# A change to a kernel

A Trainium2 kernel in Tile. Each change is traced through the code before it is run; then its result is given, and at the end why.

## The inputs

From the reference program:

~~~python
D_MODEL = 1024
BATCH = 1
SEQ = 512
DEPTH = 2
MEM_LEN = 256
HEAD_DIM = 64
N_SB_HEADS = 8
N_FOX_HEADS = 8
N_MEM_HEADS = 4
MEM_HEAD_DIM = 128
SB_W = N_SB_HEADS * HEAD_DIM
FOX_W = N_FOX_HEADS * HEAD_DIM
MEM_W = N_MEM_HEADS * MEM_HEAD_DIM
N_BRANCH = 3
IN_W = 3 * SB_W + 3 * FOX_W + N_FOX_HEADS + MEM_W
D_FF = ((8 * D_MODEL // 3 + 127) // 128) * 128
Q_BLOCK = 128
RMS_EPS = 1e-6
kernel_name = 'hybrid_sb_fox_mem_macaron'
_drawn_inputs = setup_inputs
def setup_inputs(seed: int = 0) -> dict:
    key = jax.random.key(seed)
    ks = jax.random.split(key, 32)
    L = DEPTH
    def w(k, shape, fan_in):
        return jax.random.normal(k, shape, jnp.float32) * (fan_in ** -0.5)
    def gain(k, shape):
        return 1.0 + 0.05 * jax.random.normal(k, shape, jnp.float32)
    return {
        'x': jax.random.normal(ks[0], (BATCH, SEQ, D_MODEL), jnp.float32),
        'mem': jax.random.normal(ks[1], (BATCH, MEM_LEN, D_MODEL), jnp.float32),
        'ffn1_pre_g': gain(ks[2], (L, D_MODEL)),
        'ffn1_post_g': gain(ks[3], (L, D_MODEL)),
        'ffn1_w_gate': w(ks[4], (L, D_MODEL, D_FF), D_MODEL),
        'ffn1_w_up': w(ks[5], (L, D_MODEL, D_FF), D_MODEL),
        'ffn1_w_down': w(ks[6], (L, D_FF, D_MODEL), D_FF),
        'mix_pre_g': gain(ks[7], (L, D_MODEL)),
        'mix_post_g': gain(ks[8], (L, D_MODEL)),
        'w_in': w(ks[9], (L, D_MODEL, IN_W), D_MODEL),
        'b_forget': 2.0 + 0.5 * jax.random.normal(ks[10], (L, N_FOX_HEADS), jnp.float32),
        'mem_norm_g': gain(ks[11], (D_MODEL,)),
        'w_mem_kv': w(ks[12], (L, D_MODEL, 2 * MEM_W), D_MODEL),
        'w_gate': w(ks[13], (L, D_MODEL, N_BRANCH * D_MODEL), D_MODEL),
        'b_gate': 0.02 * jax.random.normal(ks[14], (L, N_BRANCH * D_MODEL), jnp.float32),
        'w_br_sb': w(ks[15], (L, SB_W, D_MODEL), SB_W),
        'w_br_fox': w(ks[16], (L, FOX_W, D_MODEL), FOX_W),
        'w_br_mem': w(ks[17], (L, MEM_W, D_MODEL), MEM_W),
        'w_out': w(ks[18], (L, D_MODEL, D_MODEL), D_MODEL),
        'ffn2_pre_g': gain(ks[19], (L, D_MODEL)),
        'ffn2_post_g': gain(ks[20], (L, D_MODEL)),
        'ffn2_w_gate': w(ks[21], (L, D_MODEL, D_FF), D_MODEL),
        'ffn2_w_up': w(ks[22], (L, D_MODEL, D_FF), D_MODEL),
        'ffn2_w_down': w(ks[23], (L, D_FF, D_MODEL), D_FF),
    }
def setup_inputs(seed=0):
    import zlib
    import numpy as np
    out = dict(_drawn_inputs(seed))
    spreads = {}
    factors = {'mem_norm_g': 5.854, 'b_gate': 7.169}
    for name, (base, spread) in spreads.items():
        noise = np.random.default_rng([zlib.crc32(name.encode()), seed]).standard_normal(out[name].shape)
        drawn = base * np.exp(spread * noise) if base else spread * noise
        out[name] = __import__('jax').numpy.asarray(drawn.astype(out[name].dtype))
    for name, factor in factors.items():
        out[name] = (out[name] * factor).astype(out[name].dtype)
    return out
~~~

## The kernel

This version passes the check below. Parts that the changes do not touch are left out, as marked.

~~~python
import math
from contextlib import ExitStack
import concourse.bass as bass
import concourse.tile as tile
from concourse import mybir
from concourse.masks import make_identity
from concourse._compat import with_exitstack
F32 = mybir.dt.float32
F32R = mybir.dt.float32r
BF16 = mybir.dt.bfloat16
AF = mybir.ActivationFunctionType
ALU = mybir.AluOpType
AX = mybir.AxisListType
PSUM = bass.MemoryType.PSUM
P = 128
EPS = 1e-6
@with_exitstack
def kernel_body(
    ctx: ExitStack,
    tc: tile.TileContext,
    x: bass.AP,
    mem: bass.AP,
# ... lines 23 to 45 left out
):
    nc = tc.nc
    _, S, D = x.shape
    M = mem.shape[1]
    L = w_in.shape[0]
    NT = S // P
    ND = D // P
    MT = M // P
    HD = 64
    NP = 4
    NH = 8
    HEAD_ROWS = ((slice(0, HD), slice(HD, P), 0), (slice(HD, P), slice(0, HD), 1))
    NMH = 4
    FF_CHUNKS = (6, 8, 8)
    TRI = (0, 512, 896, 1152)
    TRIW = 1408
    QLO = (0, 128, 256, 256)
    cst = ctx.enter_context(tc.tile_pool(name="cst", bufs=1))
    sb = ctx.enter_context(tc.tile_pool(name="sb", bufs=1))
    ps = ctx.enter_context(tc.tile_pool(name="ps", bufs=1, space=PSUM))
    nc.scalar.preload_act_table_set("natural_log_exp_and_others")
    ident = cst.tile([P, P], F32, name="ident")
    make_identity(nc, ident)
    ident16 = cst.tile([P, P], BF16, name="ident16")
    mean_w = cst.tile([P, P], F32, name="mean_w")
    nc.vector.memset(mean_w[:], 1.0 / D)
    eps_t = cst.tile([P, 1], F32, name="eps_t")
    nc.vector.memset(eps_t[:], EPS)
    one_t = cst.tile([P, 1], F32, name="one_t")
    nc.vector.memset(one_t[:], 1.0)
    negones = cst.tile([P, P], F32R, name="negones")
    negtri = cst.tile([P, P], F32R, name="negtri")
    causal16 = cst.tile([P, P], BF16, name="causal16")
    strict16 = cst.tile([P, P], BF16, name="strict16")
    sel = cst.tile([104, NH], F32R, name="sel")
    def tmp(name):
        return sb.tile([P, S], F32, tag="f32t", bufs=5, name=name)
    BUFS = {"u": 4, "v": 6, "q": 2, "k": 2, "o": 8, "tri": 2, "raw": 2, "rs": 1, "wh": 4, "wl": 4, "f": 4}
    def stile(shape, tag, name, dt=F32R):
        return sb.tile(shape, dt, tag=tag, bufs=BUFS[tag], name=name)
    def blk(tag, name):
        return stile([P, 2, S], tag, name)
    def pbank(tag, name):
        return ps.tile([P, S], F32, tag=tag, bufs=4, name=name)
    gain_srcs = (ffn1_pre_g, ffn1_post_g, mix_pre_g, mix_post_g, ffn2_pre_g, ffn2_post_g)
    LD = L * ND
    gains = cst.tile([P, 6, L, ND], F32, name="gains")
    memg = cst.tile([P, ND], F32, name="memg")
    nbgate = cst.tile([P, L, 3 * ND], F32, name="nbgate")
    bfor = cst.tile([104, L], F32, name="bfor")
    vec0 = cst.tile([LD, P], F32, name="vec0")
    nc.sync.dma_start(vec0[:], gain_srcs[0].rearrange("l (d p) -> (l d) p", p=P))
    def first_gain():
        pt = pbank("z", "vec0_t")
        nc.tensor.transpose(pt[:, 0:LD], vec0[:], ident[0:LD, 0:LD])
        nc.scalar.copy(gains[:, 0].rearrange("p l d -> p (l d)"), pt[:, 0:LD])
# ... lines 102 to 117 left out
    def more_constants():
        nc.vector.tensor_copy(ident16[:], ident[:])
        t0 = tmp("c0")
        nc.vector.memset(t0[:, :P], -1.0)
        nc.vector.tensor_copy(negones[:], t0[:, :P])
        nc.gpsimd.affine_select(out=t0[:, P:2 * P], in_=t0[:, :P], pattern=[[-1, P]], compare_op=ALU.is_ge,
                                fill=0.0, base=0, channel_multiplier=1)
        nc.vector.tensor_copy(negtri[:], t0[:, P:2 * P])
        nc.vector.memset(t0[:, 2 * P:3 * P], 0.0)
        nc.gpsimd.affine_select(out=t0[:, 3 * P:], in_=t0[:, 2 * P:3 * P], pattern=[[-1, P]], compare_op=ALU.is_ge,
                                fill=-1e30, base=0, channel_multiplier=1)
        nc.vector.tensor_copy(causal16[:], t0[:, 3 * P:])
        nc.gpsimd.affine_select(out=t0[:, 3 * P:], in_=t0[:, 2 * P:3 * P], pattern=[[1, P]], compare_op=ALU.is_gt,
                                fill=-1e30, base=0, channel_multiplier=-1)
        nc.vector.tensor_copy(strict16[:], t0[:, 3 * P:])
        t1 = tmp("c1")
        nc.vector.memset(t1[:104, :8], 0.0)
        for c in (0, 32, 64, 96):
            nc.vector.tensor_scalar(t1[c:c + 8, :8], ident[c:c + 8, c:c + 8], -1.0, None, ALU.mult)
        nc.vector.tensor_copy(sel[:], t1[:104, :8])
        nc.vector.memset(bfor[:], 0.0)
        with nc.allow_non_contiguous_dma(reason="small vectors"):
            for c in (0, 32, 64, 96):
                nc.gpsimd.dma_start(bfor[c:c + 8, :], b_forget.rearrange("l h -> h l"))
    HALVES = (slice(0, S // 2), slice(S // 2, S))
    FULL = slice(0, S)
    def halves_of(c):
        return [h for h in HALVES if c.start <= h.start < c.stop]
    def split(h_ap, l_ap, src, scale=None):
        if scale is None:
            nc.scalar.copy(h_ap, src)
            nc.vector.tensor_tensor(l_ap, src, h_ap.bitcast(F32), ALU.subtract)
        else:
            nc.scalar.activation(h_ap, src, AF.Copy, scale=scale)
            nc.vector.scalar_tensor_tensor(l_ap, src, scale, h_ap.bitcast(F32), ALU.mult, ALU.subtract)
    def log1p_exp(t, z, bias=0.0):
        nc.scalar.activation(t, z, AF.Exp, bias=bias)
        nc.vector.tensor_scalar(t, t, 2.0 ** 62, None, ALU.min)
        nc.scalar.activation(t, t, AF.Ln, bias=one_t[:t.shape[0]])
    def sigmoid_neg(t, z, bias):
        log1p_exp(t, z, bias=bias)
        nc.vector.scalar_tensor_tensor(t, z, bias, t, ALU.add, ALU.max)
        nc.scalar.activation(t, t, AF.Exp, scale=-1.0)
    def mm3(pt, lh, ll, rh, rl, start, stop, free=False):
        nc.tensor.matmul(pt, lh, rh, start=start, stop=False, skip_group_check=free)
        nc.tensor.matmul(pt, lh, rl, start=False, stop=False, skip_group_check=free)
        nc.tensor.matmul(pt, ll, rh, start=False, stop=stop, skip_group_check=free)
    def gemm(pt, units, m, act, ks=None):
        last = sum(un.nk for un in units) - 1
        for un in units:
            for k in range(un.nk):
                kk = un.k0 + k
                if ks is not None and kk not in ks:
                    continue
                c = slice(m * P, (m + 1) * P)
                ah, al = act(kk)
                mm3(pt, un.h[:, k, c], un.l[:, k, c], ah, al, kk == 0, kk == last)
                yield 3 * pt.shape[1] * PE_US
    def pair_act(ts):
        return lambda k, c=FULL: (ts[k // 2][:, k % 2, 0, c], ts[k // 2][:, k % 2, 1, c])
    def list_act(ts):
        return lambda k, c=FULL: (ts[k][:, 0, c], ts[k][:, 1, c])
    PE_US = 1 / 2370.0
    class Unit:
        def __init__(self, src, k0, nk, c0, ncol, name, scale=None):
            self.src, self.k0, self.nk, self.c0, self.ncol, self.name, self.scale = src, k0, nk, c0, ncol, name, scale
            self.h = None
        def load(self):
            if self.h is not None:
                return
            shape = [P, self.nk, self.ncol]
            raw = stile(shape, "raw", "raw_" + self.name, F32)
            nc.sync.dma_start(raw[:], self.src[self.k0 * P:(self.k0 + self.nk) * P, self.c0:self.c0 + self.ncol]
                              .rearrange("(k p) c -> p k c", p=P))
            self.h = stile(shape, "wh", "wh_" + self.name)
            self.l = stile(shape, "wl", "wl_" + self.name)
            split(self.h[:], self.l[:], raw[:], scale=self.scale)
    def wpair(src, ktiles, c0, name, scale=None):
        return [Unit(src, k, min(4, ktiles - k), c0, 256, f"{name}_{k}", scale) for k in range(0, ktiles, 4)]
    class Queue:
        AHEAD = 4
        def __init__(self):
            self.jobs, self.at, self.gen, self.hold = [], 0, None, False
        def add(self, units, run):
            self.jobs.append((units, run))
            return len(self.jobs)
        def step(self, limit):
            while True:
                if self.gen is None:
                    if self.at >= limit:
                        return None
                    for un in self.jobs[self.at][0]:
                        un.load()
                    if not self.hold:
                        self.load_ahead()
                    self.gen = self.jobs[self.at][1]()
                for us_ in self.gen:
                    return us_
                self.gen = None
                self.at += 1
        def load_ahead(self):
            ahead, i = 0, self.at + 1
            while i < len(self.jobs) and ahead < self.AHEAD:
                for un in self.jobs[i][0]:
                    un.load()
                    ahead += 1
                i += 1
            self.hold = False
        def until(self, n):
            while self.step(n) is not None:
                pass
        def weave(self, chain, limit):
            t = 0.0
            for kind, us_ in chain:
                if kind == "pe":
                    t += us_
                    continue
                if kind == "load":
                    self.load_ahead()
                    continue
                ready = t + us_
                while t < ready:
                    dt = self.step(limit)
                    t = ready if dt is None else t + dt
    Q = Queue()
    def newton_rstd(r, nt, ms):
        nc.scalar.activation(r, ms, AF.Ln, bias=eps_t[:])
        nc.scalar.activation(r, r, AF.Exp, scale=-0.5)
        nc.vector.scalar_tensor_tensor(nt, ms, EPS, r, ALU.add, ALU.mult)
        nc.vector.scalar_tensor_tensor(nt, nt, -0.5, r, ALU.mult, ALU.mult)
        nc.vector.scalar_tensor_tensor(r, nt, 1.5, r, ALU.add, ALU.mult)
    class Norm:
        def __init__(self, name, tag=None):
            self.name, self.last = name, {}
            self.acc = stile([P, S], tag, "acc_" + name, F32) if tag else tmp("acc_" + name)
        def square(self, d, src, c):
            if d == 0:
                nc.scalar.square(self.acc[:, c], src)
                return
            sq = tmp(f"sq_{self.name}_{d}_{c.start}")
            nc.scalar.square(sq[:, c], src)
            self.accumulate(d, sq[:, c], c)
        def square2(self, i, src, c):
            n = c.stop - c.start
            sq = tmp(f"sq_{self.name}_{i}_{c.start}")
            s2 = sq[:, :2 * n].rearrange("p (e q) -> p e q", e=2)
            nc.scalar.square(s2, src)
            if i == 0:
                nc.gpsimd.tensor_tensor(self.acc[:, c], s2[:, 0], s2[:, 1], ALU.add)
            else:
                for e in range(2):
                    self.accumulate(2 * i + e, s2[:, e], c)
        def accumulate(self, d, sq, c):
            if d == ND - 1:
                self.last[c.start] = sq
            else:
                nc.gpsimd.tensor_tensor(self.acc[:, c], self.acc[:, c], sq, ALU.add)
        def rstd(self, c):
            pt = pbank("z", f"ms_{self.name}_{c.start}")
            nc.tensor.matmul(pt[:, c], mean_w[:], self.acc[:, c], start=True, stop=False)
            nc.tensor.matmul(pt[:, c], mean_w[:], self.last[c.start], start=False, stop=True)
            r = self.acc[:, c]
            newton_rstd(r, tmp(f"nt_{self.name}_{c.start}")[:, c], pt[:, c])
            return r.unsqueeze(1).broadcast_to([P, 2, c.stop - c.start])
    hT = []
    hsave = nc.dram_tensor("hsave", (ND // 2, P, 2, S), F32, kind="Internal").ap()
    def new_h(name):
        hT[:] = [stile([P, 2, S], "o", f"h{name}_{i}", F32) for i in range(ND // 2)]
    def new_f(name):
        return [stile([P, 2, S], "f", f"{name}_{i}", F32) for i in range(ND // 2)]
    class Sub:
        def __init__(self, name, g_post, g_pre, deferred=False):
            self.name, self.g_post, self.g_pre, self.deferred = name, g_post, g_pre, deferred
            self.us, self.turned = [], {}
        def begin(self):
            self.fs, self.nrm = new_f("f" + self.name), Norm("f" + self.name)
        def gained(self, d, c):
            f = self.fs[d // 2][:, d % 2]
            for h in halves_of(c):
                self.nrm.square(d, f[:, h], h)
            nc.scalar.activation(f[:, c], f[:, c], AF.Copy, scale=self.g_post[:, d:d + 1])
        def alloc(self):
            if not self.us:
                self.nxt = Norm("h" + self.name, "rs" if self.deferred else None)
                self.us = [stile([P, 2, 2, S], "u", f"us_{self.name}_{i}") for i in range(ND // 2)]
        def pre_h(self, i, c):
            for e in range(2):
                nc.scalar.activation(self.us[i][:, e, 0, c], hT[i][:, e, c], AF.Copy,
                                     scale=self.g_pre[:, 2 * i + e:2 * i + e + 1])
        def pre_l(self, i, c):
            for e in range(2):
                nc.vector.scalar_tensor_tensor(self.us[i][:, e, 1, c], hT[i][:, e, c],
                                               self.g_pre[:, 2 * i + e:2 * i + e + 1],
                                               self.us[i][:, e, 0, c].bitcast(F32), ALU.mult, ALU.subtract)
        def residual(self, c):
            r = self.nrm.rstd(c)
            for i in range(ND // 2):
                f, h = self.fs[i][:, :, c], hT[i][:, :, c]
                nc.vector.tensor_tensor(f, f, r, ALU.mult)
                nc.vector.tensor_tensor(h, h, f, ALU.add)
                if self.deferred:
                    self.pre_h(i, c)
                    if i > 0:
                        self.pre_l(i - 1, c)
                else:
                    self.nxt.square2(i, h, c)
                    for e in range(2):
                        nc.scalar.activation(f[:, e], h[:, e], AF.Copy, scale=self.g_pre[:, 2 * i + e:2 * i + e + 1])
            if self.deferred:
                self.pre_l(ND // 2 - 1, c)
                for i in range(ND // 2):
                    self.nxt.square2(i, hT[i][:, :, c], c)
        def normed(self, c):
            r = self.nxt.rstd(c)
            for i in range(ND // 2):
                f = self.fs[i][:, :, c]
                nc.vector.tensor_tensor(f, f, r, ALU.mult)
                split(self.us[i][:, :, 0, c], self.us[i][:, :, 1, c], f)
        def token_h(self):
            self.hs = [stile([P, D], "v", f"hs{t}", F32) for t in range(NT)]
            for t in range(NT):
                for hf in range(2):
                    self.turn(hT, t, hf)
                    (nc.scalar.copy if hf else nc.vector.tensor_copy)(self.hs[t][:, hf * S:(hf + 1) * S], self.turned.pop((t, hf))[:])
                    yield 0.45
        def turn(self, src, t, hf):
            pt = self.turned[t, hf] = pbank("z", f"tt{t}_{hf}")
            for e in range(4):
                nc.tensor.transpose(pt[:, e * P:(e + 1) * P], src[2 * hf + e // 2][:, e % 2, t * P:(t + 1) * P], ident[:])
        def finish(self, c):
            tiles = range(c.start // P, c.stop // P)
            yield ("wait", W_RSTD)
            if c == HALVES[0]:
                for t in tiles:
                    self.turn(self.fs, t, 0)
            n = len(tiles)
            pt = pbank("z", f"ms_out{c.start}")
            for i, t in enumerate(tiles):
                for k, sq in enumerate((self.nrm.acc[:, c], self.nrm.last[c.start])):
                    nc.tensor.matmul(pt[:, i:i + 1], sq[:, i * P:(i + 1) * P], mean_w[:, 0:1],
                                     start=(i == 0 and k == 0), stop=(i == n - 1 and k == 1))
            st = sb.tile([P, 2 * n], F32, tag="st4", bufs=4, name=f"rst{c.start}")
            r, nt = st[:, :n], st[:, n:]
            newton_rstd(r, nt, pt[:, :n])
            for hf in range(2):
                for t in tiles:
                    if (t, hf) not in self.turned:
                        self.turn(self.fs, t, hf)
            yield ("pe", 1.5)
            for hf in range(2):
                for i, t in enumerate(tiles):
                    o = self.hs[t][:, hf * S:(hf + 1) * S]
                    nc.vector.scalar_tensor_tensor(o, self.turned.pop((t, hf))[:], r[:, i:i + 1], o, ALU.mult, ALU.add)
                    nc.sync.dma_start(out[0, t * P:(t + 1) * P, hf * S:(hf + 1) * S], o)
            if c == HALVES[0]:
                yield ("wait", 5.0)
                for t in range(c.stop // P, NT):
                    self.turn(self.fs, t, 0)
                yield ("pe", 0.9)
        def factors(self):
            yield ("wait", W_DF0)
            self.nxt.rstd(HALVES[0])
            yield ("pe", 0.9)
            yield ("wait", W_DF1)
            self.nxt.rstd(HALVES[1])
            yield ("pe", 0.9)
        def chain(self, c):
            self.alloc()
            Q.hold = True
            yield ("wait", W_RSTD)
            self.residual(c)
            yield ("load", 0)
            yield ("pe", 0.9)
            if self.deferred:
                if c == HALVES[0]:
                    yield ("wait", W_DF)
                else:
                    yield from self.factors()
                return
            yield ("wait", W_RES)
            self.normed(c)
            yield ("pe", 0.9)
            yield ("wait", W_U)
    W_DF, W_DF0, W_DF1 = 9.0, 4.0, 12.0
    W_RSTD, W_RES, W_U = 2.0, 8.0, 2.5
    def ffn(l, src, wg, wu, wd, dst, name, aside=None):
        hid, st = {}, {}
        tags = ["q"] * 2 + ["k"] * 2 + ["o"] * 4 + ["v"] * 2
        act = lambda k, c=FULL: pair_act(src.us)(k, c)
        def hidden(f, pg, pu):
            s, r = tmp(f"s{name}_{f}"), src.nxt.acc
            nc.vector.tensor_tensor(s[:], pg[:], r[:], ALU.mult)
            nc.scalar.activation(s[:], s[:], AF.Silu)
            nc.vector.tensor_tensor(s[:], pu[:], s[:], ALU.mult)
            nc.gpsimd.tensor_tensor(s[:], s[:], r[:], ALU.mult)
            hid[f] = blk(tags[f % len(tags)], f"hid{name}_{f}")
            split(hid[f][:, 0], hid[f][:, 1], s[:])
            if f == sum(FF_CHUNKS) - 1:
                tc.keep_in_program_order(nc.scalar.preload_act_table_set("natural_log_exp_and_others"))
        def halved(f, ug, uu, half):
            if half == 0:
                st["p"] = [pbank("mm", f"p{x}{name}_{f + m}") for x in "gu" for m in range(2)]
            c = HALVES[half]
            for i, pt in enumerate(st["p"]):
                yield from gemm(pt[:, c], (ug, uu)[i // 2], i % 2, lambda k: act(k, c))
            if half == 1:
                for m in range(2):
                    hidden(f + m, st["p"][m], st["p"][2 + m])
        def gates(f, ug):
            st[f] = [pbank("mm", f"pg{name}_{f + m}") for m in range(2)]
            for m in range(2):
                yield from gemm(st[f][m][:], ug, m, act)
        def ups(f, uu):
            for m in range(2):
                pu = pbank("mm", f"pu{name}_{f + m}")
                yield from gemm(pu[:], uu, m, act)
                hidden(f + m, st[f][m], pu)
        def down_out(ci, d, pt, c):
            if ci == 0 and d == 0:
                dst.begin()
            f = dst.fs[d // 2][:, d % 2, c]
            if ci == 0:
                nc.scalar.copy(f, pt[:, c])
            else:
                nc.vector.tensor_tensor(f, f, pt[:, c], ALU.add)
            if ci == len(FF_CHUNKS) - 1:
                dst.gained(d, c)
        f0, marks = 0, {}
        for ci, nch in enumerate(FF_CHUNKS):
            for f in range(f0, f0 + nch, 2):
                ug = wpair(wg[l], ND, f * P, f"g{name}_{f}")
                uu = wpair(wu[l], ND, f * P, f"u{name}_{f}")
                if f == 0:
                    marks["first_a"] = Q.add(ug + uu, lambda ug=ug, uu=uu: halved(0, ug, uu, 0))
                    marks["first_b"] = Q.add([], lambda ug=ug, uu=uu: halved(0, ug, uu, 1))
                else:
                    Q.add(ug, lambda f=f, ug=ug: gates(f, ug))
                    Q.add(uu, lambda f=f, uu=uu: ups(f, uu))
            if ci == 0 and name == "a0":
                Q.add([], vectors)
            if aside is not None and ci == len(FF_CHUNKS) - 1:
                Q.add([], aside)
            hact = lambda k, c=FULL, f0=f0: (hid[f0 + k][:, 0, c], hid[f0 + k][:, 1, c])
            down(wd[l, f0 * P:(f0 + nch) * P], nch, hact, lambda d, pt, c, ci=ci: down_out(ci, d, pt, c),
                 f"d{name}_{ci}", marks if ci == len(FF_CHUNKS) - 1 else None)
            f0 += nch
        return marks
    def down(w, ktiles, act, emit, name, marks=None, slow_k=None):
        st = {}
        def group(dp, un):
            for m in range(2):
                d = 2 * dp + m
                pt = pbank("mm", f"p{name}_{d}")
                yield from gemm(pt[:], un, m, act)
                emit(d, pt, FULL)
        def late(uns, half):
            if half == 0:
                st["p"] = [pbank("mm", f"p{name}_{ND // 2 + i}") for i in range(4)]
            c = HALVES[half]
            for i, pt in enumerate(st["p"]):
                yield from gemm(pt[:, c], uns[i // 2], i % 2, lambda k: act(k, c))
                emit(ND // 2 + i, pt, c)
        def slow(uns):
            pts = [pbank("mm", f"p{name}_{i}") for i in range(4)]
            for ks in (range(slow_k), range(slow_k, ktiles)):
                for i, pt in enumerate(pts):
                    yield from gemm(pt[:], uns[i // 2], i % 2, act, ks)
                    if ks.stop == ktiles:
                        emit(i, pt, FULL)
        uns = [wpair(w, ktiles, dp * 256, f"{name}_{dp}") for dp in range(ND // 2)]
        if slow_k is not None:
            Q.add(uns[0] + uns[1], lambda: slow(uns[:2]))
        for dp in range(2 if slow_k is not None else 0, 2 if marks is not None else ND // 2):
            Q.add(uns[dp], lambda dp=dp: group(dp, uns[dp]))
        if marks is not None:
            marks["late_a"] = Q.add(uns[2] + uns[3], lambda: late(uns[2:], 0))
            marks["late_b"] = Q.add([], lambda: late(uns[2:], 1))
    mem_rstd = cst.tile([P, MT, 2], F32, name="mem_rstd")
    def mem_norm(l, mn):
        mn[:] = [stile([P, ND, M], "tri", f"mn{l}_{i}") for i in range(2)]
        raws = []
        for t in range(MT):
            raw = stile([P, D], "v", f"mraw{l}_{t}", F32)
            nc.sync.dma_start(raw[:], mem[0, t * P:(t + 1) * P, :])
            if l == 0:
                ss = mem_rstd[:, t]
                nc.scalar.activation(mn[t][:, 0:D // M], raw[:].rearrange("p (a b) -> p a b", b=M), AF.Square,
                                     accum_out=ss[:, 0:1])
                nc.vector.tensor_scalar(ss[:, 0:1], ss[:, 0:1], 1.0 / D, EPS, ALU.mult, ALU.add)
                nc.scalar.activation(ss[:, 1:2], ss[:, 0:1], AF.Ln)
                nc.scalar.activation(ss[:, 1:2], ss[:, 1:2], AF.Exp, scale=-0.5)
                nc.vector.tensor_scalar(ss[:, 0:1], ss[:, 0:1], ss[:, 1:2], None, ALU.mult)
                nc.vector.tensor_scalar(ss[:, 0:1], ss[:, 0:1], ss[:, 1:2], None, ALU.mult)
                nc.vector.tensor_scalar(ss[:, 0:1], ss[:, 0:1], -0.5, 1.5, ALU.mult, ALU.add)
                nc.vector.tensor_scalar(ss[:, 1:2], ss[:, 1:2], ss[:, 0:1], None, ALU.mult)
            nc.vector.tensor_scalar(raw[:], raw[:], mem_rstd[:, t, 1:2], None, ALU.mult)
            raws.append(raw)
        yield 0.0
        for i in range(ND // 2):
            pt = pbank("z", f"mt{l}_{i}")
            for j in range(2):
                for t in range(MT):
                    nc.tensor.transpose(pt[:, j * M + t * P:j * M + (t + 1) * P],
                                        raws[t][:, (2 * i + j) * P:(2 * i + j + 1) * P], ident[:])
            for j in range(2):
                d = 2 * i + j
                src = pt[:, j * M:(j + 1) * M]
                nc.scalar.activation(mn[0][:, d], src, AF.Copy, scale=memg[:, d:d + 1])
                nc.vector.scalar_tensor_tensor(mn[1][:, d], src, memg[:, d:d + 1],
                                               mn[0][:, d].bitcast(F32), ALU.mult, ALU.subtract)
            yield 0.45
    def mem_kv(l, mn, ks, vs):
        mact = lambda k: (mn[0][:, k], mn[1][:, k])
        def keys(c, un):
            kt = stile([P, 2, 2, M], "v", f"mk{l}_{c}")
            for m in range(2):
                pt = pbank("mm", f"pmk{l}_{c}_{m}")
                yield from gemm(pt[:, :M], un, m, mact)
                split(kt[:, 0, m], kt[:, 1, m], pt[:, :M])
            ks.append(kt)
        def values(c, un):
            vt = stile([P, 2, MT, 256], "v", f"mv{l}_{c}")
            pt = yield from vproj(un, mact, range(MT), f"pmv{l}_{c}")
            split(vt[:, 0].rearrange("p t c -> p (t c)"), vt[:, 1].rearrange("p t c -> p (t c)"), pt[:])
            vs.append(vt)
        for c in range(2):
            un = wpair(w_mem_kv[l], ND, c * 256, f"mk{l}_{c}")
            Q.add(un, lambda c=c, un=un: keys(c, un))
        for c in range(2):
            un = wpair(w_mem_kv[l], ND, 512 + c * 256, f"mv{l}_{c}")
            last = Q.add(un, lambda c=c, un=un: values(c, un))
        return last
# ... lines 550 to 563 left out
    def tri_tile(name):
        t = stile([P, 2, TRIW], "tri", name)
        nc.gpsimd.memset(t[:, :, TRI[3]:TRI[3] + P].bitcast(F32), 0.0)
        return t
    def attend(pv, j, vts, pj, tri, ot, name):
        r, rl, _ = HEAD_ROWS[j]
        for kt in range(NT):
            lo = QLO[kt]
            v = vts[kt // 2][:, 2 * (kt % 2) + pj, 2 * j:2 * j + 2, :].rearrange("p e c -> p (e c)")
            for part in range(2):
                nc.tensor.matmul(pv[:, lo:], v, tri[:, part, TRI[kt]:TRI[kt] + S - lo], start=(kt == 0 and part == 0),
                                 stop=(kt == NT - 1 and part == 1), skip_group_check=True)
        s = tmp("s" + name)
        nc.scalar.copy(s[r], pv[rl])
        nc.vector.tensor_tensor(s[r], pv[r], s[r], ALU.add)
        split(ot[r, 0], ot[r, 1], s[r])
    def stick_head(q, k, vts, pj, j, ot, name):
# ... lines 581 to 603 left out
        yield ("pe", 1.5)
        yield ("wait", W_SB0)
        wt = tri_tile("w" + name)
        for kt in order:
# ... lines 608 to 623 left out
        yield ("pe", 2.0)
        yield ("wait", W_SB1)
        attend(pbank("mm", "pv" + name), j, vts, pj, wt, ot, name)
        yield ("pe", 1.2)
    def fox_head(q, k, vts, pj, j, hd, cs, ot, name):
# ... lines 629 to 631 left out
        for i in range(NT):
# ... lines 633 to 640 left out
            st = sb.tile([P, 2], F32, tag="st", bufs=8, name=f"st{name}_{i}")
# ... lines 642 to 647 left out
        yield ("pe", 2.6)
        yield ("wait", W_FX0)
        tri = tri_tile("pt" + name)
        for kt in range(NT):
# ... lines 652 to 657 left out
        yield ("pe", 1.1)
        yield ("wait", W_FX1)
        attend(pbank("mm", "pv" + name), j, vts, pj, tri, ot, name)
        yield ("pe", 1.2)
    def mem_head(q, ks, vs, hd, ot, name):
        scale = P ** -0.5
        pts = []
        for i2 in range(NT // 2):
# ... lines 666 to 672 left out
            st = sb.tile([P, 4], F32, tag="st4", bufs=4, name=f"st{name}_{i2}")
            p = tmp(f"p{name}_{i2}")
            nc.vector.tensor_reduce(st[:, 0:2], pz[:].rearrange("p (e m) -> p e m", e=2), AX.X, ALU.max, negate=True)
            nc.vector.tensor_scalar(st[:, 0:2], st[:, 0:2], scale, None, ALU.mult)
            for e in range(2):
                c = slice(e * M, (e + 1) * M)
                nc.scalar.activation(p[:, c], pz[:, c], AF.Exp, bias=st[:, e:e + 1], scale=scale,
                                     accum_out=st[:, 2 + e:3 + e])
            nc.vector.reciprocal(st[:, 2:4], st[:, 2:4])
# ... lines 682 to 684 left out
            pts.append(p)
        yield ("pe", 1.3)
        yield ("wait", W_MM0)
        tri = stile([P, 2, TRIW], "tri", "pt" + name)
        for kt in range(MT):
            pt = pbank("z", f"pt{name}_{kt}")
# ... lines 691 to 693 left out
            c = slice(kt * S, (kt + 1) * S)
            split(tri[:, 0, c], tri[:, 1, c], pt[:])
        yield ("pe", 0.9)
        yield ("wait", W_MM1)
        pv = pbank("mm", "pv" + name)
        for kt in range(MT):
            c = slice(kt * S, (kt + 1) * S)
            vc = slice((hd % 2) * P, (hd % 2 + 1) * P)
            v = vs[hd // 2]
            mm3(pv[:], v[:, 0, kt, vc], v[:, 1, kt, vc], tri[:, 0, c], tri[:, 1, c], kt == 0, kt == MT - 1)
        split(ot[:, 0], ot[:, 1], pv[:])
        yield ("pe", 1.3)
    W_SB0, W_SB1 = 7.0, 7.0
    W_FX0, W_FX1 = 6.0, 5.0
    W_MM0, W_MM1 = 4.0, 3.5
    def forget_cumsum(l, act, holder):
        raw = sb.tile([P, ND, NH], F32, tag="wfr", bufs=1, name=f"wfr{l}")
        with nc.allow_non_contiguous_dma(reason="eight columns"):
            nc.sync.dma_start(raw[:], w_in[l, :, 3072:3080].rearrange("(k p) c -> p k c", p=P))
        wf = [stile([P, ND, 104], "v", f"wf{l}_{i}") for i in range(2)]
        for i in range(2):
            nc.vector.memset(wf[i][:].bitcast(F32), 0.0)
        for c in (0, 32, 64, 96):
            split(wf[0][:, :, c:c + 8], wf[1][:, :, c:c + 8], raw[:])
        pt = pbank("mm", f"pfl{l}")
        for k in range(ND):
            mm3(pt[:104], wf[0][:, k], wf[1][:, k], *act(k), k == 0, k == ND - 1)
            yield 3 * S * PE_US
        a, b = tmp(f"fa{l}"), tmp(f"fb{l}")
        nc.vector.tensor_scalar(b[:104], pt[:104], bfor[:, l:l + 1], -1.0, ALU.add, ALU.mult)
        log1p_exp(a[:104], b[:104])
        nc.vector.tensor_tensor(a[:104], b[:104], a[:104], ALU.max)
        nc.vector.tensor_tensor_scan(b[:104], one_t[:104].broadcast_to([104, S]), a[:104], 0.0, ALU.mult, ALU.subtract)
        cs = sb.tile([104, S], F32R, tag="cs", bufs=1, name=f"cs{l}")
        nc.vector.tensor_copy(cs[:], b[:104])
        for c in (32, 96):
            nc.vector.tensor_tensor(cs[c:c + 8], b[c:c + 8], cs[c:c + 8].bitcast(F32), ALU.subtract)
        holder["cs"] = cs
    def mixing(l, src, ks, vs, dst):
        act = lambda k, c=FULL: pair_act(src.us)(k, c)
        st, marks = {}, {}
        def q_mem(uns, half):
            if half == 0:
                st["p"] = [pbank("mm", f"pqm{l}_{i}") for i in range(NMH)]
            c = HALVES[half]
            for i, pt in enumerate(st["p"]):
                yield from gemm(pt[:, c], uns[i // 2], i % 2, lambda k: act(k, c))
            if half == 1:
                st["qm"] = [blk("qk"[i % 2], f"qm{l}_{i}") for i in range(NMH)]
                for i in range(NMH):
                    split(st["qm"][i][:, 0], st["qm"][i][:, 1], st["p"][i][:])
        def v_half(br, c, un):
            for i in range(NT // 2):
                vt = stile([P, 4, 4, HD], "v", f"v{l}_{br}_{c}_{i}")
                st.setdefault(("v", br, c), []).append(vt)
                pt = yield from vproj(un, act, (2 * i, 2 * i + 1), f"pv{l}_{br}_{c}_{i}")
                split(vt[:, :, 0:4:3, :], vt[:, :, 1:3, :], pt[:].rearrange("p (a e c) -> p a e c", a=4, e=2))
        def proj(key, un, scale):
            nm = f"{key[0]}{l}_{key[1]}_{key[2]}"
            pt = pbank("mm", "p" + nm)
            yield from gemm(pt[:], [un], 0, act)
            if key[0] == "q":
                t = st[key] = blk("q", nm)
                for r, ro, j in HEAD_ROWS:
                    split(t[r, j], t[ro, j], pt[r], scale=scale)
            else:
                t = st[key] = stile([P, 3, S], "k", nm)
# ... lines 761 to 763 left out
        def project(br, p):
            base = br * 1536
            if p % 2 == 0:
                un = wpair(w_in[l], ND, base + 1024 + p * P, f"v{l}_{br}_{p}")
                Q.add(un, lambda: v_half(br, p // 2, un))
            for x, off, scale in (("q", 0, 0.125), ("k", 512, None)):
                un1 = Unit(w_in[l], 0, ND, base + off + p * P, P, f"{x}{l}_{br}_{p}")
                marks[br, p] = Q.add([un1], lambda x=x, un1=un1, scale=scale: proj((x, br, p), un1, scale))
# ... lines 772 to 810 left out
        def out_emit(d, pt, c):
            if d == 0:
                dst.begin()
                new_h(f"m{l}")
                for i in range(ND // 2):
                    nc.sync.dma_start(hT[i][:], hsave[i])
            nc.scalar.copy(dst.fs[d // 2][:, d % 2, c], pt[:, c])
            dst.gained(d, c)
        down(w_out[l], ND, lambda k, c=FULL: list_act(st["ms"])(k, c), out_emit, f"wo{l}", marks, slow_k=6)
        def run():
# ... lines 821 to 824 left out
            def mems():
                gens = [mem_head(st["qm"][i], ks, vs, i, st["o", 2][i], f"m{l}_{i}") for i in range(NMH)]
                def part(g):
                    for kind, us_ in g:
                        yield (kind, us_)
                        if kind == "wait":
                            return
                yield from part(gens[0])
                for i in range(NMH):
                    if i + 1 < NMH:
                        yield from ((k_, u_) for k_, u_ in part(gens[i + 1]) if k_ == "pe")
                    yield from gens[i]
            Q.weave(mems(), marks[0, 0])
            for br in range(2):
                st["o", br] = [blk("o", f"o{l}_{br}_{p}") for p in range(NP)]
                for p in range(NP):
                    Q.until(marks[br, p])
                    q, k = st.pop(("q", br, p)), st.pop(("k", br, p))
                    vt = st["v", br, p // 2]
                    for j in range(2):
                        nm = f"{'sf'[br]}{l}_{p}_{j}"
                        ot = st["o", br][p]
                        if br == 0:
                            head = stick_head(q, k, vt, p % 2, j, ot, nm)
                        else:
                            head = fox_head(q, k, vt, p % 2, j, 2 * p + j, st["cs"], ot, nm)
                        Q.weave(head, marks["m", br, p])
                Q.until(marks["m", br, NP - 1])
        marks["run"] = run
        return marks
    LAYERS = range(L)
    kvs = [([], []) for _ in LAYERS]
    subs = [Sub("x", None, gains[:, 0, 0], True)]
    for l in LAYERS:
        subs.append(Sub(f"a{l}", gains[:, 1, l], gains[:, 2, l]))
        subs.append(Sub(f"b{l}", gains[:, 3, l], gains[:, 4, l], True))
        subs.append(Sub(f"c{l}", gains[:, 5, l], gains[:, 0, l + 1] if l < L - 1 else None, l < L - 1))
    def start(sub, half):
        c = HALVES[half]
        for t in range(2 * half, 2 * half + 2):
            ts_ = slice(t * P, (t + 1) * P)
            for hf in range(2):
                pt = pbank("z", f"xt{t}_{hf}")
                for e in range(4):
                    d = 4 * hf + e
                    nc.tensor.transpose(pt[:, e * P:(e + 1) * P], xraw[t][:, d * P:(d + 1) * P], ident[:])
                for i in range(2):
                    nc.vector.tensor_copy(hT[2 * hf + i][:, :, ts_],
                                          pt[:, i * 256:(i + 1) * 256].rearrange("p (e q) -> p e q", e=2))
            yield ("pe", 0.9)
        if half == 0:
            first_gain()
        for i in range(ND // 2):
            sub.pre_h(i, c)
            sub.pre_l(i, c)
        for i in range(ND // 2):
            sub.nxt.square2(i, hT[i][:, :, c], c)
        if half == 1:
            yield from sub.factors()
    def boundary(sub, before, now, after):
        Q.until(before["late_a"])
        Q.weave(sub.chain(HALVES[0]), now)
        Q.until(before["late_b"])
        Q.weave(sub.chain(HALVES[1]), after)
    new_h("x")
    subs[0].alloc()
    xraw = [stile([P, D], "v", f"xraw{t}", F32) for t in range(NT)]
    mc = None
    for l in LAYERS:
        i, mn = 3 * l, []
        ma = ffn(l, subs[i], ffn1_w_gate, ffn1_w_up, ffn1_w_down, subs[i + 1], f"a{l}",
                 lambda l=l, mn=mn: mem_norm(l, mn))
        kv_end = mem_kv(l, mn, *kvs[l])
        mb = mixing(l, subs[i + 1], *kvs[l], subs[i + 2])
        if l == 0:
            for half in range(2):
                for t in range(2 * half, 2 * half + 2):
                    nc.sync.dma_start(xraw[t][:], x[0, t * P:(t + 1) * P, :])
                for un in Q.jobs[0][0][2 * half:2 * half + 2]:
                    un.load()
                Q.weave(start(subs[0], half), ma["first_b"])
            more_constants()
        else:
            boundary(subs[i], mc, mc["late_b"], ma["first_b"])
        boundary(subs[i + 1], ma, kv_end, mb["first_a"])
        mb["run"]()
        mc = ffn(l, subs[i + 2], ffn2_w_gate, ffn2_w_up, ffn2_w_down, subs[i + 3], f"c{l}",
                 subs[i + 3].token_h if l == L - 1 else None)
        boundary(subs[i + 2], mb, mb["late_b"], mc["first_b"])
    Q.until(mc["late_a"])
    Q.weave(subs[-1].finish(HALVES[0]), mc["late_b"])
    Q.until(mc["late_b"])
    for step in subs[-1].finish(HALVES[1]):
        pass
_INS = ['x', 'mem', 'ffn1_pre_g', 'ffn1_post_g', 'ffn1_w_gate', 'ffn1_w_up', 'ffn1_w_down',
        'mix_pre_g', 'mix_post_g', 'w_in', 'b_forget', 'mem_norm_g', 'w_mem_kv', 'w_gate', 'b_gate',
        'w_br_sb', 'w_br_fox', 'w_br_mem', 'w_out',
        'ffn2_pre_g', 'ffn2_post_g', 'ffn2_w_gate', 'ffn2_w_up', 'ffn2_w_down']
def kernel(**inputs):
    import numpy as _np
    import concourse.bacc as _bacc
    from concourse.bass_utils import run_bass_kernel_spmd as _run
    nc = _bacc.Bacc("TRN2", target_bir_lowering=False, num_devices=1)
    arrays, args = {}, []
    for name in _INS:
        a = _np.ascontiguousarray(inputs[name])
        arrays[f"in_{name}_dram"] = a
        args.append(nc.dram_tensor(f"in_{name}_dram", a.shape, mybir.dt.from_np(a.dtype), kind="ExternalInput").ap())
    args.append(nc.dram_tensor("out_0_dram", (1, 512, 1024), F32, kind="ExternalOutput").ap())
    with tile.TileContext(nc) as tc:
        kernel_body(tc, *args)
    r = _run(nc, [arrays], core_ids=[0])
    return r.results[0]["out_0_dram"]
~~~

## The check

Each version is built for the chip and then run in the instruction-level simulator with its race detector on. The run must end, and the outputs must be finite and agree with the reference within bounds. A version can fail by a data race, a semaphore race, a deadlock, NaN or inf, wrong values, a read of memory that it has not written, or a refusal by the build. The simulator fills memory that was never written with NaN and refuses most reads of bytes that still belong to an earlier tile. Tile gives a tile its slot at its first write; tiles of one tag take their slots in the order in which the code first writes them, while other ready work may be reordered; a deadlock over slots is found when the kernel is built. The race detector takes semaphore waits and drains, with what follows from them, as order. Queue order serves between TensorE's matmuls and transposes, except in the row-tile case below; on another engine it does not order a compute instruction's write after an earlier compute instruction's read, whatever the distance. It also counts as data races, when nothing orders them, two engines on one PSUM bank and 32-partition quadrant, reads included; two matmuls from different row tiles of one tiling mode into one bank and quadrant; and two Pool instructions in which different Q7 cores both read or both write the same 16 partitions, the cores being counted from each operand's start partition. A wait on an engine's compute instruction covers its earlier compute instructions. Most reads of SBUF or PSUM bytes last written under another tensor's name are refused, padding included.

## Change 1, to the kernel above

~~~diff
--- before.py
+++ after.py
@@ -180,6 +180,7 @@
     PE_US = 1 / 2370.0
     class Unit:
         def __init__(self, src, k0, nk, c0, ncol, name, scale=None):
+            self.tags = ("wh", "wl")
             self.src, self.k0, self.nk, self.c0, self.ncol, self.name, self.scale = src, k0, nk, c0, ncol, name, scale
             self.h = None
         def load(self):
@@ -189,9 +190,13 @@
             raw = stile(shape, "raw", "raw_" + self.name, F32)
             nc.sync.dma_start(raw[:], self.src[self.k0 * P:(self.k0 + self.nk) * P, self.c0:self.c0 + self.ncol]
                               .rearrange("(k p) c -> p k c", p=P))
-            self.h = stile(shape, "wh", "wh_" + self.name)
-            self.l = stile(shape, "wl", "wl_" + self.name)
-            split(self.h[:], self.l[:], raw[:], scale=self.scale)
+            if isinstance(self.tags, str):
+                both = stile([P, 2] + shape[1:], self.tags, "w_" + self.name)
+                self.h, self.l = both[:, 0], both[:, 1]
+            else:
+                self.h = stile(shape, self.tags[0], "wh_" + self.name)[:]
+                self.l = stile(shape, self.tags[1], "wl_" + self.name)[:]
+            split(self.h, self.l, raw[:], scale=self.scale)
     def wpair(src, ktiles, c0, name, scale=None):
         return [Unit(src, k, min(4, ktiles - k), c0, 256, f"{name}_{k}", scale) for k in range(0, ktiles, 4)]
     class Queue:
@@ -215,9 +220,9 @@
                     return us_
                 self.gen = None
                 self.at += 1
-        def load_ahead(self):
+        def load_ahead(self, n=AHEAD):
             ahead, i = 0, self.at + 1
-            while i < len(self.jobs) and ahead < self.AHEAD:
+            while i < len(self.jobs) and ahead < n:
                 for un in self.jobs[i][0]:
                     un.load()
                     ahead += 1
@@ -233,7 +238,7 @@
                     t += us_
                     continue
                 if kind == "load":
-                    self.load_ahead()
+                    self.load_ahead(us_)
                     continue
                 ready = t + us_
                 while t < ready:
@@ -311,6 +316,8 @@
                                                self.us[i][:, e, 0, c].bitcast(F32), ALU.mult, ALU.subtract)
         def residual(self, c):
             r = self.nrm.rstd(c)
+            yield ("pe", 0.9)
+            yield ("wait", W_R0)
             for i in range(ND // 2):
                 f, h = self.fs[i][:, :, c], hT[i][:, :, c]
                 nc.vector.tensor_tensor(f, f, r, ALU.mult)
@@ -319,20 +326,25 @@
                     self.pre_h(i, c)
                     if i > 0:
                         self.pre_l(i - 1, c)
+                        self.nxt.square2(i - 1, hT[i - 1][:, :, c], c)
                 else:
                     self.nxt.square2(i, h, c)
                     for e in range(2):
                         nc.scalar.activation(f[:, e], h[:, e], AF.Copy, scale=self.g_pre[:, 2 * i + e:2 * i + e + 1])
+                yield ("wait", W_PAIR)
             if self.deferred:
-                self.pre_l(ND // 2 - 1, c)
-                for i in range(ND // 2):
-                    self.nxt.square2(i, hT[i][:, :, c], c)
+                i = ND // 2 - 1
+                self.pre_l(i, c)
+                self.nxt.square2(i, hT[i][:, :, c], c)
         def normed(self, c):
             r = self.nxt.rstd(c)
+            yield ("pe", 0.9)
+            yield ("wait", W_N0)
             for i in range(ND // 2):
                 f = self.fs[i][:, :, c]
                 nc.vector.tensor_tensor(f, f, r, ALU.mult)
                 split(self.us[i][:, :, 0, c], self.us[i][:, :, 1, c], f)
+                yield ("wait", W_NPAIR)
         def token_h(self):
             self.hs = [stile([P, D], "v", f"hs{t}", F32) for t in range(NT)]
             for t in range(NT):
@@ -385,22 +397,21 @@
             self.alloc()
             Q.hold = True
             yield ("wait", W_RSTD)
-            self.residual(c)
-            yield ("load", 0)
-            yield ("pe", 0.9)
+            yield from self.residual(c)
             if self.deferred:
                 if c == HALVES[0]:
                     yield ("wait", W_DF)
                 else:
                     yield from self.factors()
+                    yield ("load", 2)
                 return
+            yield ("load", 4)
             yield ("wait", W_RES)
-            self.normed(c)
-            yield ("pe", 0.9)
-            yield ("wait", W_U)
-    W_DF, W_DF0, W_DF1 = 9.0, 4.0, 12.0
-    W_RSTD, W_RES, W_U = 2.0, 8.0, 2.5
-    def ffn(l, src, wg, wu, wd, dst, name, aside=None):
+            yield from self.normed(c)
+    W_DF, W_DF0, W_DF1 = 0.0, 0.0, 4.0
+    W_R0, W_PAIR, W_N0, W_NPAIR = 1.5, 2.2, 1.5, 1.3
+    W_RSTD, W_RES = 2.0, 2.0
+    def ffn(l, src, wg, wu, wd, dst, name, spare, aside=None):
         hid, st = {}, {}
         tags = ["q"] * 2 + ["k"] * 2 + ["o"] * 4 + ["v"] * 2
         act = lambda k, c=FULL: pair_act(src.us)(k, c)
@@ -448,6 +459,9 @@
                 ug = wpair(wg[l], ND, f * P, f"g{name}_{f}")
                 uu = wpair(wu[l], ND, f * P, f"u{name}_{f}")
                 if f == 0:
+                    marks["early"] = ug + uu
+                    for un, place in zip(ug + uu, ("tri", "tri", (spare, spare), (spare, spare))):
+                        un.tags = place
                     marks["first_a"] = Q.add(ug + uu, lambda ug=ug, uu=uu: halved(0, ug, uu, 0))
                     marks["first_b"] = Q.add([], lambda ug=ug, uu=uu: halved(0, ug, uu, 1))
                 else:
@@ -881,7 +895,10 @@
             sub.nxt.square2(i, hT[i][:, :, c], c)
         if half == 1:
             yield from sub.factors()
-    def boundary(sub, before, now, after):
+    def boundary(sub, before, now, after, early=()):
+        Q.until(before["late_a"] - 1)
+        for un in early:
+            un.load()
         Q.until(before["late_a"])
         Q.weave(sub.chain(HALVES[0]), now)
         Q.until(before["late_b"])
@@ -892,7 +909,7 @@
     mc = None
     for l in LAYERS:
         i, mn = 3 * l, []
-        ma = ffn(l, subs[i], ffn1_w_gate, ffn1_w_up, ffn1_w_down, subs[i + 1], f"a{l}",
+        ma = ffn(l, subs[i], ffn1_w_gate, ffn1_w_up, ffn1_w_down, subs[i + 1], f"a{l}", "v",
                  lambda l=l, mn=mn: mem_norm(l, mn))
         kv_end = mem_kv(l, mn, *kvs[l])
         mb = mixing(l, subs[i + 1], *kvs[l], subs[i + 2])
@@ -905,12 +922,12 @@
                 Q.weave(start(subs[0], half), ma["first_b"])
             more_constants()
         else:
-            boundary(subs[i], mc, mc["late_b"], ma["first_b"])
+            boundary(subs[i], mc, mc["late_b"], ma["first_b"], ma["early"])
         boundary(subs[i + 1], ma, kv_end, mb["first_a"])
         mb["run"]()
-        mc = ffn(l, subs[i + 2], ffn2_w_gate, ffn2_w_up, ffn2_w_down, subs[i + 3], f"c{l}",
+        mc = ffn(l, subs[i + 2], ffn2_w_gate, ffn2_w_up, ffn2_w_down, subs[i + 3], f"c{l}", "o",
                  subs[i + 3].token_h if l == L - 1 else None)
-        boundary(subs[i + 2], mb, mb["late_b"], mc["first_b"])
+        boundary(subs[i + 2], mb, mb["late_b"], mc["first_b"], mc["early"])
     Q.until(mc["late_a"])
     Q.weave(subs[-1].finish(HALVES[0]), mc["late_b"])
     Q.until(mc["late_b"])
~~~

### Trace

1. The hunks in order.
- `Unit.__init__`: adds `self.tags`, default `("wh", "wl")`.
- `Unit.load`: a string tag gives one tile `[P, 2, nk, ncol]` holding h and l; a pair gives two tiles.
- `load_ahead(n=AHEAD)` and `weave`: the look-ahead count comes from the chain.
- `residual`, `normed`: become generators; the deferred `square2` moves into the loop.
- `chain`: "load" still comes after `residual`, or now after `factors()` for the deferred second half, and the deferred first half has none; new waits.
- `ffn`: the four f == 0 units go to "tri", "tri", (spare, spare), (spare, spare).
- `boundary`: loads `early` before the job `late_a`.
- Calls: spare is "v" for ffn1, "o" for ffn2.

2. Builder details. `AHEAD` is a class-body name defined above the `def`, so the default is 4. `both[:, 0]` is an F32R AP of shape `[P, 4, 256]`, which `split` and `un.h[:, k, c]` take; ScalarE and VectorE write SBUF as before.

3. Slot sizes. A `wpair` unit is 4 × 256 × 4 B = 4096 B per half. `both` is 8192 B; "tri" is sized by 2 × 1408 × 4 = 11264 B. "v" holds `[P, D]` F32 = 4096 B and "o" holds `[P, 2, S]` = 4096 B. No tag grows.

4. ffn1 of layer 0, tag "v" (6 slots). The `xraw` tiles are four "v" tiles; the two uu units add four more. Order of first writes:
- half 0: xraw0, xraw1; then `Q.jobs[0][0][0:2]`, the ug units, both "tri".
- `Q.weave(start(subs[0], 0), ...)`: `start` yields only "pe" kinds in half 0, so no job is stepped.
- half 1: xraw2, xraw3; then uu0.h, uu0.l, uu1.h, uu1.l as writes 5 to 8.
Writes 7 and 8 need two xraw released. The xraw0/1 readers are the half-0 transposes, which depend on no weight. No cycle.

5. Tag "tri" (2 slots). ug0 and ug1 fill both. Their readers are `halved(0, ..., 0)` and `halved(0, ..., 1)`, which end in `first_b`. The next "tri" writes are `mn` in the aside job of the last chunk, far later. For ffn2 the earlier users are the head tiles in `mb["run"]()`, consumed before the boundary. For ffn1 of layer 1 the earlier users are ffn2's ug units, done since that `first_b`. The two slots suffice.

6. ffn2, tag "o" (8 slots): who is live at the early load? `boundary(subs[i + 2], mb, ..., mc["early"])` runs `Q.until(mb["late_a"] - 1)`. `Q.add` returns the length, so this runs every job before `late_a`, ending with `slow` of `w_out`. In `slow`, `emit(0, ...)` calls `out_emit`, which does `new_h` and four DMAs from `hsave`: four "o" tiles, live through ffn2 as the residual. The four uu tiles follow: 4 + 4 = 8. That fits only if no other "o" tile is still needed.

7. Is anything else on "o"? `st["o", br]` are three sets of four; merge consumes them before `slow` runs, and `slow` needs all eight k of `ms`. `st["ms"]` is eight `[P, 2, S]` tiles read by `late(uns[2:], 0/1)`. Its tag lies in merge, which is left out. One printed fact bears on it: in the passing code hT takes four "o" slots while `ms` still has `late` readers, so likely at most four `ms` tiles are "o". If four were, hT plus `ms` would fill the tag and the uu splits would wait for `late_b`. They would then stand in the code ahead of the `late_a` evacuations on ScalarE, which as ready work may be reordered before them. `late` holds four "mm" banks, and its matmuls need only the `w_out` units, so the question moves to whether those are loaded first.

8. Are the `late` weights loaded before the early units? At the start of `slow`, `load_ahead` runs since `hold` is False (reset by `("load", 4)` in the mixing boundary). It calls `load()` on the four `late_a` units, ahead of the early ones in code. `slow` itself holds four units in "wh"/"wl" (4 slots), so the splits wait for `slow`'s matmuls; that order exists unchanged. The `late` matmuls need no ScalarE work behind the early splits, so any `ms` slot frees without a cycle, apart from half 1 writing banks that half 0's copy reads; that case rests on the unseen tag.

9. `hid` on "o" in ffn2. `tags[f % 10]` gives q,q,k,k for f = 0..3 and "o" for f = 4, 5. By then `first_b` has released the uu tiles: hT 4 + hid 4 = 8 at most. For ffn1 of layer 1 the "v" spares are loaded while ffn2's last chunk (f = 14..21: o,o,o,o,v,v,q,q) keeps hid18 and hid19 on "v" until `late_b`: 2 + 4 = 6, exactly the count. Layer 0's mem k/v tiles were released after `mem_head`. `hs` exists only for l = L − 1, after which no early load occurs.

10. The hold across deferred boundaries. Half 0 yields no "load", so `hold` stays True through `late_b`, whose unit list is empty. In half 1 `first_a`'s units are loaded already. `("load", 2)` with `at` on `first_a` or `first_b` loads ug for f = 2 on "wh", free since `late_b`. `hold` becomes False, and later jobs load their own units at start.

11. Interleaving that reads too early? In half 1 the waits step `first_a` and then possibly `first_b` (limit `first_b`), whose `hidden` reads `src.nxt.acc` as rstd, and whose matmuls read `us` half 1. `first_a` costs 4 × 8 × 3 × 256/2370 = 10.37 in 32 steps of 0.324. The waits in chain order:
- W_RSTD 2.0: 7 steps, t = 2.27.
- +0.9, W_R0 1.5: 5 steps.
- four W_PAIR 2.2: 7 steps each, 28 steps.
Total 40 steps against 32. After 7 + 5 + 7 + 7 = 26 steps, the third pair wait (after i = 2) needs 7 and only 6 remain in `first_a`. `step(limit)` returns None only when `at >= limit`; `mc["first_b"]` is the length after adding `first_b`, so index `first_b − 1` is that job itself and runs. Its first step issues `mm3` on `act(0, HALVES[1])`, `us[0]`, whose h and l are written (i = 0, 1). The fourth wait, after i = 3, runs 7 more steps: k = 1..7 of bank 0. `pre_h(3)` is traced, `pre_l(2)` is traced at i = 3, but `pre_l(3, c)` stands after the loop. Steps k = 6, 7 read `us[3][:, e, 1, HALVES[1]]` in `matmul(pt, lh, rl)` before any write to those bytes is traced. `alloc` made `us` fresh; half 0 wrote only columns 0..255.

12. Overshoot check: each wait sets `ready = t + us_` from the current t, so counts are ceil(w/0.324): 2.0 → 7, 1.5 → 5, 2.2 → 7 (6 × 0.324 = 1.94). The count of 40 holds; even 39 would reach k = 6. Nothing of `first_a` ran earlier, since half 0's limit is `late_b`. The old code traced all of `residual` after 7 steps.

13. Remaining places. The non-deferred boundary has limit `mb["first_a"]`, which reads half 0 only. `factors` adds W_DF1 4.0, 13 steps, total 53 of 64, so `hidden` stays after both `rstd`. The "f32t" order changes little.

14. Weighing. The slot counts close on printed lines, step 8 apart. The read in step 11 is certain on every schedule: Tile takes dependencies in trace order, so the read precedes the write, and the bytes belong to the earlier "u" tile of `subs[1]`. It is first met at the boundary after mixing in layer 0. The forecast is a refused read of another tile's data.

Verdict before the run: it reads memory that it has not written, or goes out of bounds (chance of passing: 4 in 100).

### Result

The version read memory that it had not written, or went out of bounds.

~~~text
RuntimeError: Attempt to read data for sbuf tensor us_b0_3_7950 (id: 889) accessed memory that's potentially conflicting with
  - us_a0_3_2775 (line 85, id: 329)
~~~

## Trying a fix

Step 11 found this fault: at layer 0's boundary into ffn2, `first_b` steps read the low half of `us_b0_3` (id 889) before `pre_l(3, c)` is traced, so its bytes still belong to `us_a0_3` (id 329). The tail must precede the last `W_PAIR` wait.

~~~diff
--- before.py
+++ after.py
@@ -332,9 +332,8 @@
                     for e in range(2):
                         nc.scalar.activation(f[:, e], h[:, e], AF.Copy, scale=self.g_pre[:, 2 * i + e:2 * i + e + 1])
+                if self.deferred and i == ND // 2 - 1:
+                    self.pre_l(i, c)
+                    self.nxt.square2(i, hT[i][:, :, c], c)
                 yield ("wait", W_PAIR)
-            if self.deferred:
-                i = ND // 2 - 1
-                self.pre_l(i, c)
-                self.nxt.square2(i, hT[i][:, :, c], c)
         def normed(self, c):
             r = self.nxt.rstd(c)
~~~

Before i = 3 the waits take 7 + 5 + 21 = 33 steps; only the last enters `first_b`, reading the written `us[0]`. All of `us` is traced before the next seven, and with `W_DF1` the total is 53 of 64, so `hidden` follows both `rstd` calls. The last square now holds its "f32t" slot over one more wait, in which no job needs such a tile. The unseen tags of `ms` remain the risk. Chance of passing: 83 in 100.

The patched version passed the check.

The pass confirms the reordering; the patched version was not run on a chip. It cures the fault and keeps every wait. "The tail must precede the last `W_PAIR` wait" is too strong: dropping that wait for the deferred tail would also do. The cure rests on the step count, since the limit still admits `first_b` before the last pair is traced. The pass also clears the doubt about the tags of `ms`, a left-out line.

## Why change 1 failed

The rule comes from the code and the message: a read traced before its writer gets no dependency on that write and finds the slot's earlier bytes. The kernel before the change had the same job limit, but it traced `residual` whole after 7 steps, so every byte of `us` had its write in the trace before `first_b` could start.

A chip would be harmed too (not run): by the code, these matmuls take stale low halves, likely a small error in one gate bank at each deferred boundary.

The trace in hindsight. Step 11 decided it, and it holds. The forecast of step 14 holds too: it placed the refused read at layer 0's boundary after mixing, over a tile of `subs[1]`. The counts in steps 12 and 13 (7, 5, 7; 53 of 64) recompute correctly, and the patched version keeps them.

Steps 7 and 8 rested on the tag of `st["ms"]` in the left-out merge. The patched version built and passed, and slot deadlocks are found at build, so that doubt is settled. Step 13's claim that `mb["first_a"]` reads half 0 only rested on a mark set in left-out lines. The trace named no second fault, and the pass shows none.

To carry over. When a producer is split into a generator whose waits let queued consumer jobs be traced in between, count the steps those waits admit against the job limit. Check that no job can read a part of the producer's output before the write of that part is traced.
